# A change to a kernel

A Trainium2 kernel in Tile. Each change is traced through the code before it is run; then its result is given, and at the end why.

## The inputs

From the reference program:

~~~python
D_MODEL = 1024
BATCH = 1
SEQ = 2048
DEPTH = 1
DN_HEADS = 4
DN_HEAD_DIM = 128
DN_WIDTH = DN_HEADS * DN_HEAD_DIM
DN_QKV_WIDTH = 3 * DN_WIDTH
DN_CONV = 4
DN_CHUNK = 64
SWA_HEADS = 8
SWA_KV_HEADS = 2
SWA_HEAD_DIM = 64
SWA_GROUP = SWA_HEADS // SWA_KV_HEADS
SWA_WIDTH = SWA_HEADS * SWA_HEAD_DIM
SWA_KV_WIDTH = SWA_KV_HEADS * SWA_HEAD_DIM
WINDOW = 128
SWA_BLOCK = 128
REL_BUCKETS = 32
REL_MAX_DIST = 128
N_BRANCHES = 2
D_FF = ((8 * D_MODEL // 3 + 255) // 256) * 256
D_IN = DN_QKV_WIDTH + DN_WIDTH + 2 * DN_HEADS + SWA_WIDTH + 2 * SWA_KV_WIDTH + N_BRANCHES * D_MODEL
EPS = 1e-6
kernel_name = "hybrid_gdn_swa_gated_merge"
_drawn_inputs = setup_inputs
def setup_inputs(seed: int = 0) -> dict:
    key = jax.random.key(seed)
    ks = jax.random.split(key, 20)
    f32 = jnp.float32
    L = DEPTH
    def nrm(k, shape, scale):
        return jax.random.normal(k, shape, f32) * scale
    dt = jnp.exp(jax.random.uniform(ks[5], (L, DN_HEADS), f32, math.log(1e-3), math.log(1e-1)))
    return {
        "x": nrm(ks[0], (BATCH, SEQ, D_MODEL), 1.0),
        "attn_norm": 1.0 + nrm(ks[1], (L, D_MODEL), 0.02),
        "w_in": nrm(ks[2], (L, D_MODEL, D_IN), D_MODEL ** -0.5),
        "dn_conv": nrm(ks[3], (L, DN_CONV, DN_QKV_WIDTH), DN_CONV ** -0.5),
        "dn_a_log": jnp.log(jax.random.uniform(ks[4], (L, DN_HEADS), f32, 1.0, 16.0)),
        "dn_dt_bias": dt + jnp.log(-jnp.expm1(-dt)),
        "dn_out_norm": 1.0 + nrm(ks[6], (L, DN_HEAD_DIM), 0.02),
        "swa_q_norm": 1.0 + nrm(ks[7], (L, SWA_HEAD_DIM), 0.02),
        "swa_k_norm": 1.0 + nrm(ks[8], (L, SWA_HEAD_DIM), 0.02),
        "swa_sinks": nrm(ks[9], (L, SWA_HEADS), 0.5),
        "rel_bias": nrm(ks[10], (REL_BUCKETS, SWA_HEADS), 0.1),
        "w_branch_dn": nrm(ks[11], (L, DN_WIDTH, D_MODEL), DN_WIDTH ** -0.5),
        "w_branch_swa": nrm(ks[12], (L, SWA_WIDTH, D_MODEL), SWA_WIDTH ** -0.5),
        "w_out": nrm(ks[13], (L, D_MODEL, D_MODEL), D_MODEL ** -0.5),
        "ffn_norm": 1.0 + nrm(ks[14], (L, D_MODEL), 0.02),
        "w_gate": nrm(ks[15], (L, D_MODEL, D_FF), D_MODEL ** -0.5),
        "w_up": nrm(ks[16], (L, D_MODEL, D_FF), D_MODEL ** -0.5),
        "w_down": nrm(ks[17], (L, D_FF, D_MODEL), D_FF ** -0.5),
    }
def setup_inputs(seed=0):
    import zlib
    import numpy as np
    out = dict(_drawn_inputs(seed))
    spreads = {}
    factors = {'attn_norm': 4.384,
     'dn_out_norm': 8.0,
     'swa_q_norm': 8.0,
     'swa_k_norm': 8.0,
     'swa_sinks': 200.0,
     'rel_bias': 24.277,
     'ffn_norm': 13.859}
    for name, (base, spread) in spreads.items():
        noise = np.random.default_rng([zlib.crc32(name.encode()), seed]).standard_normal(out[name].shape)
        drawn = base * np.exp(spread * noise) if base else spread * noise
        out[name] = __import__('jax').numpy.asarray(drawn.astype(out[name].dtype))
    for name, factor in factors.items():
        out[name] = (out[name] * factor).astype(out[name].dtype)
    return out
~~~

## The kernel

This version passes the check below.

~~~python
from contextlib import ExitStack
import numpy as np
import concourse.bass as bass
import concourse.tile as tile
from concourse import mybir
from concourse._compat import with_exitstack
F32 = mybir.dt.float32
F32R = mybir.dt.float32r
I32 = mybir.dt.int32
AF = mybir.ActivationFunctionType
ALU = mybir.AluOpType
AX = mybir.AxisListType
P = 128
S = 2048
D = 1024
KT = D // P
TB = 512
NT = TB // P
NB = S // TB
NH = 4
NQ = 8
DH = 64
DFF = 2816
NF = DFF // P
FSPLIT = (4, 4, 4, 4, 4, 2)
NU = 73
EPS = 1e-6
NEG = -1e30
C_ID, C_SL, C_U, C_BS, C_M16, C_M32, C_M64 = range(7)
C_BLK = 7
C_I16 = 8 * P
NCST = 8 * P + 16
KEYS = (
    [("dn", h, ty) for h in range(NH) for ty in range(4)] + [("sq", u) for u in range(4)]
    + [("g", m, a) for m in range(KT) for a in range(2)] + [("br", a, j) for a in range(2) for j in range(KT // 2)]
    + [("wo", hf, u) for hf in range(2) for u in range(4)]
    + [("up", f, a) for f in range(NF) for a in range(2)]
    + [("down", part, hf, u) for part in range(len(FSPLIT)) for hf in range(2) for u in range(FSPLIT[part] // 2)])
UNITS = {k: i for i, k in enumerate(KEYS)}
class Emitter:
    def __init__(self, ctx, tc, ins, out, nblocks):
        self.tc, self.nc, self.out = tc, tc.nc, out
        self.__dict__.update(ins)
        self.nblocks = nblocks
        pool = lambda name, bufs, **kw: ctx.enter_context(tc.tile_pool(name=name, bufs=bufs, **kw))
        self.cp = pool("const", 1)
        self.tp = pool("tiny", 2)
        self.wp = pool("w", 3)
        self.up = pool("u", NU)
        self.pacc = pool("acc", 4, space=bass.MemoryType.PSUM)
        self.paux = pool("aux", 4, space=bass.MemoryType.PSUM)
        self.nsub = 0
        self.pool_subs = 0
    def u(self, shape, dt=F32, name="u"):
        return self.up.tile([P] + list(shape), dt, name=name, tag="u")
    def pair(self, name):
        return [self.u([TB], F32R, name=name) for _ in range(2)]
    def tiny(self, shape, name, bufs=2):
        return self.tp.tile([P] + list(shape), F32, name=name, tag=name, bufs=bufs)
    def acc(self):
        return self.pacc.tile([P, TB], F32, name="acc", tag="acc")
    def aux(self):
        return self.paux.tile([P, TB], F32, name="aux", tag="aux")
    def weights(self, key, a):
        nc = self.nc
        n = a * 264 if key[0] == "skv" else 1024
        src = self.w_skv[key[1]] if key[0] == "skv" else self.w_all[UNITS[key]]
        raw = self.wp.tile([P, 1056], F32, name="wraw", tag="wraw")
        nc.sync.dma_start(out=raw[:, :n], in_=src)
        hl = []
        for j in range(2):
            hi = self.wp.tile([P, 528], F32R, name="whi", tag="whi", bufs=5)
            lo = self.wp.tile([P, 528], F32R, name="wlo", tag="wlo", bufs=5)
            r = raw[:, j * n // 2:(j + 1) * n // 2]
            nc.scalar.activation(hi[:, :n // 2], r, AF.Copy)
            self.nsub += 1
            eng = nc.gpsimd if self.pool_subs and self.nsub % self.pool_subs == 0 else nc.vector
            eng.tensor_tensor(out=lo[:, :n // 2], in0=r, in1=hi[:, :n // 2], op=ALU.subtract)
            hl.append([t[:, :n // 2].rearrange("p (a m) -> p a m", a=a // 2) for t in (hi, lo)])
        h = a // 2
        return lambda k: (hl[k // h][0][:, k % h], hl[k // h][1][:, k % h])
    def mm3(self, ps, lh, ll, rh, rl, first, last):
        mm = self.nc.tensor.matmul
        mm(ps, lh, rh, start=first, stop=False)
        mm(ps, lh, rl, start=False, stop=False)
        mm(ps, ll, rh, start=False, stop=last)
    def chan_gemm(self, ps, w, acts, k0=0):
        n = len(acts)
        for k, a in enumerate(acts):
            self.mm3(ps, *w(k0 + k), a[0], a[1], k == 0, k == n - 1)
            if k % 2 == 1:
                yield
    def tok_mm(self, ps, a, ts, wk, first, last):
        mm = self.nc.tensor.matmul
        mm(ps, a[0][:, ts], wk[0], start=first, stop=False)
        mm(ps, a[1][:, ts], wk[0], start=False, stop=False)
        mm(ps, a[0][:, ts], wk[1], start=False, stop=last)
    def rsqrt(self, y, x, t):
        v = self.nc.vector
        yi, xi = y.bitcast(I32), x.bitcast(I32)
        v.tensor_scalar(out=yi, in0=xi, scalar1=1, scalar2=None, op0=ALU.logical_shift_right)
        v.tensor_scalar(out=yi, in0=yi, scalar1=-1.0, scalar2=float(0x5F3759DF), op0=ALU.mult, op1=ALU.add)
        for _ in range(3):
            v.tensor_tensor(out=t, in0=y, in1=y, op=ALU.mult)
            v.scalar_tensor_tensor(out=t, in0=t, scalar=-0.5, in1=x, op0=ALU.mult, op1=ALU.mult)
            v.scalar_tensor_tensor(out=y, in0=t, scalar=1.5, in1=y, op0=ALU.add, op1=ALU.mult)
    def setup(self):
        nc, cp = self.nc, self.cp
        self.c = cp.tile([P, NCST], F32, name="cst_sb")
        nc.scalar.dma_start(out=self.c, in_=self.cst)
        cm = lambda i: self.c[:, i * P:(i + 1) * P]
        self.ident = cm(C_ID)
        self.sl, self.um, self.bs = cm(C_SL), cm(C_U), cm(C_BS)
        self.mlev = [cm(C_M16), cm(C_M32), cm(C_M64)]
        self.i16 = self.c[:, C_I16:C_I16 + 16]
        self.blk = cp.tile([P, P], F32R, name="blk")
        nc.scalar.activation(self.blk, cm(C_BLK), AF.Copy)
        self.g1 = cp.tile([P, KT], F32, name="g1")
        self.g2 = cp.tile([P, KT], F32, name="g2")
        self.cw = cp.tile([P, 12, 4], F32, name="cw")
        self.og = cp.tile([P, 1], F32, name="og")
        self.qkg = cp.tile([P, 2], F32, name="qkg")
        self.hp = cp.tile([P, 2, NH], F32, name="hp")
        self.snk = cp.tile([P, NQ], F32, name="snk")
        nc.scalar.dma_start(out=self.g1, in_=self.attn_norm)
        nc.scalar.dma_start(out=self.g2, in_=self.ffn_norm)
        nc.scalar.dma_start(out=self.cw, in_=self.conv)
        nc.scalar.dma_start(out=self.og, in_=self.out_gain)
        nc.scalar.dma_start(out=self.qkg, in_=self.qk_gain)
        nc.scalar.dma_start(out=self.hp, in_=self.head_par.partition_broadcast(P))
        nc.scalar.dma_start(out=self.snk, in_=self.sinks.partition_broadcast(P))
        nc.vector.tensor_scalar(out=self.og, in0=self.og, scalar1=0.5, scalar2=None, op0=ALU.mult)
        self.qg = cp.tile([P, 1], F32, name="qg")
        nc.vector.scalar_tensor_tensor(out=self.qg, in0=self.qkg[:, 0:1], scalar=DH ** -0.5,
                                       in1=self.qkg[:, 1:2], op0=ALU.mult, op1=ALU.mult)
        self.nea = cp.tile([P, NH], F32, name="nea")
        nc.scalar.activation(self.nea, self.hp[:, 0], AF.Exp)
        nc.vector.tensor_scalar(out=self.nea, in0=self.nea, scalar1=-1.0, scalar2=None, op0=ALU.mult)
        self.ccar = cp.tile([P, 12, 3], F32, name="ccar")
        nc.vector.memset(self.ccar, 0.0)
        self.state = cp.tile([P, NH, P], F32, name="state")
        nc.vector.memset(self.state, 0.0)
        self.kcar = cp.tile([P, 2, 2, P], F32R, name="kcar")
        self.vcar = cp.tile([P, P], F32, name="vcar")
        rb = self.u([8], name="rb")
        nc.scalar.dma_start(out=rb[0:33, :], in_=self.rel_bias)
        oh = self.u([384], name="oh")
        nc.scalar.dma_start(out=oh[0:33, :], in_=self.onehot)
        ps = self.aux()
        nc.tensor.matmul(ps[0:8, 0:384], rb[0:33, :], oh[0:33, :], start=True, stop=True)
        tab = self.u([384], name="tab")
        nc.vector.tensor_copy(out=tab[0:8, :], in_=ps[0:8, 0:384])
        anti = self.u([P], name="anti")
        nc.scalar.dma_start(out=anti, in_=self.flip)
        self.bias = cp.tile([P, NQ, 2 * P], F32, name="bias")
        bt = [self.u([2, 2 * P], name="bt") for _ in range(4)]
        for h in range(NQ):
            row = tab[h:h + 1, :]
            src = bass.AP(tensor=row.tensor, offset=row.offset, ap=[list(row.ap[0]), [1, P], [1, 2 * P]])
            nc.scalar.dma_start(out=bt[h // 2][:, h % 2, :], in_=src)
        for i in range(4):
            ps = self.aux()
            nc.tensor.matmul(ps, anti, bt[i], start=True, stop=True)
            nc.scalar.activation(self.bias[:, 2 * i:2 * i + 2, :], ps, AF.Copy)
    def norm_stats(self, xs, xns, nm):
        nc, v = self.nc, self.nc.vector
        for t in range(NT):
            st = self.tiny([4], nm, bufs=4)
            for hf in range(2):
                jk = self.u([TB], name="jk")
                nc.scalar.activation(jk, xs[t][hf], AF.Square, accum_out=st[:, hf:hf + 1])
            v.tensor_tensor(out=st[:, 0:1], in0=st[:, 0:1], in1=st[:, 1:2], op=ALU.add)
            v.tensor_scalar(out=st[:, 0:1], in0=st[:, 0:1], scalar1=1.0 / D, scalar2=EPS, op0=ALU.mult, op1=ALU.add)
            self.rsqrt(st[:, 1:2], st[:, 0:1], st[:, 2:3])
            for hf in range(2):
                v.tensor_scalar(out=xns[t][hf], in0=xs[t][hf], scalar1=st[:, 1:2], scalar2=None, op0=ALU.mult)
            yield
    def norm_T(self, xns, gain):
        nc = self.nc
        hs = []
        for k in range(KT):
            ps = self.aux()
            for t in range(NT):
                nc.tensor.transpose(ps[:, t * P:(t + 1) * P], xns[t][k // 4][:, (k % 4) * P:(k % 4 + 1) * P], self.ident)
            h = self.pair("h")
            g = gain[:, k:k + 1]
            nc.scalar.activation(h[0], ps, AF.Copy, scale=g)
            nc.vector.scalar_tensor_tensor(out=h[1], in0=ps, scalar=g, in1=h[0], op0=ALU.mult, op1=ALU.subtract)
            hs.append(h)
            yield
        return hs
    def load_x(self, b):
        xs = []
        for t in range(NT):
            r = slice(b * TB + t * P, b * TB + (t + 1) * P)
            xt = [self.u([TB], name="x") for _ in range(2)]
            for hf in range(2):
                self.nc.scalar.dma_start(out=xt[hf], in_=self.x[r, hf * TB:(hf + 1) * TB])
            xs.append(xt)
        return xs
    def norm1(self, b):
        xs = self.load_x(b)
        yield from self.norm_stats(xs, xs, "st1")
        return (yield from self.norm_T(xs, self.g1))
    def skv(self, b, hs):
        nc, v = self.nc, self.nc.vector
        r = type("R", (), {})()
        accs = [self.acc() for _ in range(NT)]
        for half in range(2):
            w = self.weights(("skv", half), 4)
            for j in range(2):
                for t in range(NT):
                    for k in range(2 * j, 2 * j + 2):
                        self.tok_mm(accs[t][:, 0:264], hs[half * 4 + k], slice(t * P, (t + 1) * P), w(k),
                                    half == 0 and k == 0, half == 1 and k == 3)
                yield
        kr = self.u([NT, 2, DH], name="kr")
        vt = self.u([NT, P], name="vt")
        ba = self.tiny([NT, 8], "ba")
        for t in range(NT):
            nc.scalar.activation(ba[:, t], accs[t][:, 256:264], AF.Copy)
            nc.scalar.activation(kr[:, t].rearrange("p a d -> p (a d)"), accs[t][:, 0:128], AF.Copy)
            v.tensor_copy(out=vt[:, t], in_=accs[t][:, 128:256])
        r.vt = vt
        yield
        ksq = self.u([NT, 2, DH], name="ksq")
        nc.scalar.activation(ksq, kr, AF.Square)
        st = self.tiny([3, NT * 2], "kst")
        v.tensor_reduce(out=st[:, 0], in_=ksq.rearrange("p t a d -> p (t a) d"), axis=AX.X, op=ALU.add)
        v.tensor_scalar(out=st[:, 0], in0=st[:, 0], scalar1=1.0 / DH, scalar2=EPS, op0=ALU.mult, op1=ALU.add)
        self.rsqrt(st[:, 1], st[:, 0], st[:, 2])
        yield
        r.kth, r.ktl = [], []
        for a in range(2):
            kn = self.u([NT, 2, DH], name="kn")
            rs = st[:, 1].rearrange("p (t a) -> p t a", a=2)[:, :, a].unsqueeze(2).broadcast_to([P, NT, DH])
            for d in range(2):
                v.tensor_tensor(out=kn[:, :, d], in0=kr[:, :, a], in1=rs, op=ALU.mult)
            ps = self.aux()
            for t in range(NT):
                nc.tensor.transpose(ps[:, t * P:(t + 1) * P], kn[:, t].rearrange("p e d -> p (e d)"), self.ident)
            kh, kl = self.pair("kt")
            nc.scalar.activation(kh, ps, AF.Copy)
            v.tensor_tensor(out=kl, in0=ps, in1=kh, op=ALU.subtract)
            r.kth.append(kh)
            r.ktl.append(kl)
        yield
        N16 = [P, NT, NH]
        be = self.tiny([NT, NH], "be")
        nc.scalar.activation(be, ba[:, :, 0:4], AF.Tanh, scale=0.5)
        v.tensor_scalar(out=be, in0=be, scalar1=0.5, scalar2=0.5, op0=ALU.mult, op1=ALU.add)
        w = self.tiny([4, NT, NH], "spw")
        xa, uu, zz, rr = (w[:, i] for i in range(4))
        v.tensor_tensor(out=xa, in0=ba[:, :, 4:8], in1=self.hp[:, 1].unsqueeze(1).broadcast_to(N16), op=ALU.add)
        v.scalar_tensor_tensor(out=uu, in0=xa, scalar=-1.0, in1=xa, op0=ALU.mult, op1=ALU.min)
        nc.scalar.activation(uu, uu, AF.Exp)
        v.tensor_scalar(out=zz, in0=uu, scalar1=2.0, scalar2=None, op0=ALU.add)
        v.reciprocal(out=zz, in_=zz)
        v.tensor_tensor(out=zz, in0=zz, in1=uu, op=ALU.mult)
        v.tensor_tensor(out=uu, in0=zz, in1=zz, op=ALU.mult)
        v.tensor_scalar(out=rr, in0=uu, scalar1=2.0 / 15, scalar2=2.0 / 13, op0=ALU.mult, op1=ALU.add)
        for n in (11, 9, 7, 5, 3, 1):
            v.tensor_tensor(out=rr, in0=rr, in1=uu, op=ALU.mult)
            v.tensor_scalar(out=rr, in0=rr, scalar1=2.0 / n, scalar2=None, op0=ALU.add)
        v.tensor_tensor(out=rr, in0=rr, in1=zz, op=ALU.mult)
        v.scalar_tensor_tensor(out=rr, in0=xa, scalar=0.0, in1=rr, op0=ALU.max, op1=ALU.add)
        g = self.tiny([NH, NT], "g")
        v.tensor_tensor(out=g, in0=rr.rearrange("p t h -> p h t"),
                        in1=self.nea.unsqueeze(2).broadcast_to([P, NH, NT]), op=ALU.mult)
        bt = self.tiny([NH, NT], "beta")
        v.tensor_copy(out=bt, in_=be.rearrange("p t h -> p h t"))
        ps = self.aux()
        gf = g.rearrange("p h t -> p (h t)")
        nc.tensor.matmul(ps[:, 0:16], self.um, gf, start=True, stop=True)
        nc.tensor.matmul(ps[:, 16:32], self.sl, gf, start=True, stop=True)
        eg = self.tiny([4, NH, NT], "eg")
        egf = eg.rearrange("p a h t -> p a (h t)")
        nc.scalar.activation(egf[:, 0:2], ps[:, 0:32].rearrange("p (a n) -> p a n", a=2), AF.Exp)
        v.tensor_tensor(out=egf[:, 2], in0=egf[:, 0], in1=egf[:, 1], op=ALU.mult)
        v.tensor_scalar(out=egf[:, 3], in0=egf[:, 0], scalar1=-1.0, scalar2=None, op0=ALU.mult)
        r.g, r.beta, r.eg = g, bt, eg
        yield
        return r
    def sq(self, b, hs):
        nc, v = self.nc, self.nc.vector
        accs = [self.acc() for _ in range(NT)]
        for u in range(4):
            w = self.weights(("sq", u), 2)
            for t in range(NT):
                for k in range(2):
                    self.tok_mm(accs[t], hs[u * 2 + k], slice(t * P, (t + 1) * P), w(k),
                                u == 0 and k == 0, u == 3 and k == 1)
                yield
        self.qt = [self.u([NQ, DH], name="qr") for _ in range(NT)]
        st = self.tiny([3, NT * NQ], "qst")
        for t in range(NT):
            nc.scalar.activation(self.qt[t].rearrange("p h d -> p (h d)"), accs[t], AF.Copy)
            qs = self.u([NQ, DH], name="qs")
            nc.scalar.activation(qs, self.qt[t], AF.Square)
            v.tensor_reduce(out=st[:, 0, t * NQ:(t + 1) * NQ], in_=qs, axis=AX.X, op=ALU.add)
            yield
        v.tensor_scalar(out=st[:, 0], in0=st[:, 0], scalar1=1.0 / DH, scalar2=EPS, op0=ALU.mult, op1=ALU.add)
        self.rsqrt(st[:, 1], st[:, 0], st[:, 2])
        for t in range(NT):
            rs = st[:, 1, t * NQ:(t + 1) * NQ].unsqueeze(2).broadcast_to([P, NQ, DH])
            v.tensor_tensor(out=self.qt[t], in0=self.qt[t], in1=rs, op=ALU.mult)
        yield
    def swa_tile(self, b, t, ys):
        nc, v = self.nc, self.nc.vector
        first = b == 0 and t == 0
        qn = self.qt[t]
        qT = [self.u([4, P], F32R, name="qT") for _ in range(2)]
        ps = self.aux().rearrange("p (h q) -> p h q", h=4)
        for hp in range(4):
            nc.tensor.transpose(ps[:, hp], qn[:, 2 * hp:2 * hp + 2].rearrange("p a d -> p (a d)"), self.ident)
        half = (slice(0, 64), slice(64, 128))
        for e in range(2):
            x, y = half[e], half[1 - e]
            nc.scalar.activation(qT[e][x], ps[x], AF.Copy, scale=self.qg[x])
            v.scalar_tensor_tensor(out=qT[e][y], in0=ps[x], scalar=self.qg[x], in1=qT[e][x],
                                   op0=ALU.mult, op1=ALU.subtract)
        yield
        blocks = [1] if first else [0, 1]
        pts = []
        for a in range(2):
            Ls = []
            st = self.tiny([4, 4], "ast")
            mx, den, nm, es = (st[:, i] for i in range(4))
            cs = slice(P, 2 * P) if first else slice(0, 2 * P)
            for e in range(2):
                ps = self.aux().rearrange("p (h k) -> p h k", h=2)
                L = self.u([2, 2 * P], name="L")
                Ls.append(L)
                for i in range(2):
                    for kb in blocks:
                        o = ps[:, i, kb * P:(kb + 1) * P]
                        kh, kl = self.keys(t, kb, a)
                        q, x = qT[e][:, a * 2 + i], half[e]
                        nc.tensor.matmul(o, q, kh, start=True, stop=False)
                        nc.tensor.matmul(o, q[x], kl[x], start=False, stop=True)
                for i in range(2):
                    h = 2 * i + e
                    v.tensor_tensor_reduce(out=L[:, i, cs], in0=ps[:, i, cs], in1=self.bias[:, a * 4 + h, cs],
                                           op0=ALU.add, op1=ALU.max, scale=1.0, scalar=-3e38,
                                           accum_out=mx[:, h:h + 1])
            yield
            sk = self.snk[:, a * 4:(a + 1) * 4]
            v.tensor_tensor(out=mx, in0=mx, in1=sk, op=ALU.max)
            v.tensor_scalar(out=nm, in0=mx, scalar1=-1.0, scalar2=None, op0=ALU.mult)
            v.tensor_tensor(out=es, in0=sk, in1=mx, op=ALU.subtract)
            nc.scalar.activation(es, es, AF.Exp)
            for h in range(4):
                L = Ls[h % 2][:, h // 2, cs]
                nc.scalar.activation(L, L, AF.Exp, bias=nm[:, h:h + 1], accum_out=den[:, h:h + 1])
            yield
            v.tensor_tensor(out=den, in0=den, in1=es, op=ALU.add)
            v.reciprocal(out=den, in_=den)
            for h in range(4):
                L = Ls[h % 2][:, h // 2, cs]
                v.tensor_scalar(out=L, in0=L, scalar1=den[:, h:h + 1], scalar2=None, op0=ALU.mult)
            yield
            pT = {}
            for kb in blocks:
                pT[kb] = self.u([4 * P], name="pT")
                ps = self.aux()
                for h in range(4):
                    nc.tensor.transpose(ps[:, h * P:(h + 1) * P], Ls[h % 2][:, h // 2, kb * P:(kb + 1) * P], self.ident)
                if kb:
                    nc.scalar.activation(pT[kb], ps, AF.Copy)
                else:
                    v.tensor_copy(out=pT[kb], in_=ps)
            pts.append(pT)
            yield
        ps = self.aux()
        for kb in blocks:
            for a in range(2):
                vv = self.vcar if (kb == 0 and t == 0) else self.kv.vt[:, t - 1 + kb]
                nc.tensor.matmul(ps[a * 64:(a + 1) * 64], vv[:, a * DH:(a + 1) * DH], pts[a][kb],
                                 start=kb == blocks[0], stop=kb == 1)
        for g in range(4):
            (nc.scalar.copy if g % 2 else v.tensor_copy)(out=ys[g][:, t * P:(t + 1) * P], in_=ps[:, g * P:(g + 1) * P])
        yield
    def keys(self, t, kb, a):
        j = t - 1 + kb
        if j < 0:
            return self.kcar[:, 0, a], self.kcar[:, 1, a]
        ks = slice(j * P, (j + 1) * P)
        return self.kv.kth[a][:, ks], self.kv.ktl[a][:, ks]
    def swa(self, b, ys):
        for t in range(NT):
            yield from self.swa_tile(b, t, ys)
        gp = self.nc.gpsimd
        for a in range(2):
            gp.tensor_copy(out=self.kcar[:, 0, a], in_=self.kv.kth[a][:, 3 * P:])
            gp.tensor_copy(out=self.kcar[:, 1, a], in_=self.kv.ktl[a][:, 3 * P:])
        gp.tensor_copy(out=self.vcar, in_=self.kv.vt[:, 3])
    def dn_proj(self, hs, hd):
        nc, v, gp = self.nc, self.nc.vector, self.nc.gpsimd
        r = type("R", (), {})()
        self.dn[hd] = r
        r.st = st = self.tiny([10, NT], "dst", bufs=6)
        r.s2 = []
        for ty in range(3):
            ch = hd * 3 + ty
            w = self.weights(("dn", hd, ty), 8)
            ps = self.acc()
            yield from self.chan_gemm(ps, w, hs)
            xr = self.u([TB + 4], name="xr")
            gp.tensor_copy(out=xr[:, 0:3], in_=self.ccar[:, ch])
            nc.scalar.activation(xr[:, 3:3 + TB], ps, AF.Copy)
            gp.tensor_copy(out=self.ccar[:, ch], in_=xr[:, TB:TB + 3])
            cv = self.u([TB], name="cv")
            nc.scalar.activation(cv, ps, AF.Copy, scale=self.cw[:, ch, 3:4])
            for j in range(3):
                v.scalar_tensor_tensor(out=cv, in0=xr[:, j:j + TB], scalar=self.cw[:, ch, j:j + 1],
                                       in1=cv, op0=ALU.mult, op1=ALU.add)
            th = self.u([TB], name="th")
            nc.scalar.activation(th, cv, AF.Tanh, scale=0.5)
            v.scalar_tensor_tensor(out=cv, in0=th, scalar=1.0, in1=cv, op0=ALU.add, op1=ALU.mult)
            r.s2.append(cv)
            yield
            ps = self.aux()
            for c in range(NT):
                nc.tensor.transpose(ps[:, c * P:(c + 1) * P], cv[:, c * P:(c + 1) * P], self.ident)
            pv = ps.rearrange("p (c d) -> p c d", c=NT)
            if ty < 2:
                jk = self.u([NT, P], name="jk")
                for c in range(NT):
                    nc.scalar.activation(jk[:, c], pv[:, c], AF.Square, accum_out=st[:, ty, c:c + 1])
            if ty == 1:
                x2, y2, t2 = st[:, 0:2], st[:, 2:4], st[:, 6:8]
                v.tensor_scalar(out=x2, in0=x2, scalar1=4 * EPS, scalar2=None, op0=ALU.add)
                self.rsqrt(y2, x2, t2)
                v.scalar_tensor_tensor(out=st[:, 4], in0=st[:, 1], scalar=0.5, in1=st[:, 3],
                                       op0=ALU.mult, op1=ALU.mult)
                v.tensor_tensor(out=t2, in0=y2, in1=y2, op=ALU.mult)
                v.tensor_tensor(out=st[:, 1], in0=st[:, 7], in1=self.kv.beta[:, hd], op=ALU.mult)
                v.tensor_tensor(out=st[:, 5], in0=st[:, 1], in1=self.kv.eg[:, 1, hd], op=ALU.mult)
                v.tensor_scalar(out=st[:, 0], in0=st[:, 6], scalar1=1.0 / (P * P), scalar2=None, op0=ALU.mult)
                v.tensor_scalar(out=st[:, 2], in0=st[:, 2], scalar1=P ** -0.5, scalar2=None, op0=ALU.mult)
                r.kd = self.u([NT, P], name="kd")
                v.tensor_tensor(out=r.kd, in0=pv, in1=st[:, 5].unsqueeze(2).broadcast_to([P, NT, P]), op=ALU.mult)
            if ty == 2:
                r.vb = self.u([NT, P], name="vb")
                v.tensor_tensor(out=r.vb, in0=pv, in1=st[:, 4].unsqueeze(2).broadcast_to([P, NT, P]), op=ALU.mult)
                r.s2.pop()
            yield
    def dn_z(self, hs, hd):
        nc, v = self.nc, self.nc.vector
        w = self.weights(("dn", hd, 3), 8)
        ps = self.acc()
        yield from self.chan_gemm(ps, w, hs)
        gz = self.u([TB], name="gz")
        nc.scalar.activation(gz, ps, AF.Tanh, scale=0.5)
        v.scalar_tensor_tensor(out=gz, in0=gz, scalar=1.0, in1=ps, op0=ALU.add, op1=ALU.mult)
        self.dn[hd].gz = gz
    def dn_core(self, hd, ys):
        nc, v, gp = self.nc, self.nc.vector, self.nc.gpsimd
        r = self.dn[hd]
        st = r.st
        q2, k2 = r.s2
        eg = self.kv.eg[:, :, hd]
        bc4 = lambda m: m.unsqueeze(1).broadcast_to([P, NT, P])
        gu = self.u([NT, P], name="gu")
        gp.tensor_tensor(out=gu, in0=bc4(self.um),
                         in1=self.kv.g[:, hd].unsqueeze(2).broadcast_to([P, NT, P]), op=ALU.mult)
        ps = self.aux()
        nc.tensor.matmul(ps, self.sl, gu, start=True, stop=True)
        em = self.u([NT, P], name="em")
        nc.scalar.activation(em.rearrange("p c n -> p (c n)"), ps, AF.Exp)
        gp.tensor_tensor(out=em, in0=em, in1=bc4(self.um), op=ALU.mult)
        yield
        B = self.u([NT, P], name="B")
        QE = self.u([NT, P], name="QE")
        for dst, src in ((B, k2), (QE, q2)):
            ps = self.aux()
            for c in range(NT):
                cs = slice(c * P, (c + 1) * P)
                nc.tensor.matmul(ps[:, cs], k2[:, cs], src[:, cs], start=True, stop=True)
            for c in range(NT):
                v.scalar_tensor_tensor(out=dst[:, c], in0=ps[:, c * P:(c + 1) * P], scalar=st[:, 1, c:c + 1],
                                       in1=em[:, c], op0=ALU.mult, op1=ALU.mult)
            yield
        rr = self.tiny([NT, 16], "rr")
        tmp = self.tiny([NT, 15], "rtmp")
        v.tensor_copy(out=rr, in_=self.i16.unsqueeze(1).broadcast_to([P, NT, 16]))
        bm = self.u([NT, 8, 16], name="bm")
        v.tensor_tensor(out=bm.rearrange("p c a b -> p c (a b)"), in0=B, in1=bc4(self.bs), op=ALU.mult)
        bc = self.tiny([NT, 16], "bc")
        v.tensor_reduce(out=bc, in_=bm.rearrange("p c a b -> p c b a"), axis=AX.X, op=ALU.add)
        bch = self.tp.tile([P, 2, NT, 16], F32R, name="bch", tag="bch")
        v.tensor_copy(out=bch[:, 0], in_=bc)
        v.tensor_tensor(out=bch[:, 1], in0=bc, in1=bch[:, 0], op=ALU.subtract)
        yield
        bbs = []
        for c2 in range(2):
            ps = self.aux()
            for q in range(2):
                e = self.u([2, 16, 16], F32R, name="be")
                gp.tensor_tensor(out=e, in0=bch[:, q, 2 * c2:2 * c2 + 2].unsqueeze(2).broadcast_to([P, 2, 16, 16]),
                                 in1=self.i16.unsqueeze(1).unsqueeze(3).broadcast_to([P, 2, 16, 16]), op=ALU.mult)
                nc.tensor.matmul(ps, self.blk, e, start=q == 0, stop=q == 1)
            bb = self.u([2, 16, 16], name="bb")
            nc.scalar.activation(bb.rearrange("p c a b -> p (c a b)"), ps, AF.Copy)
            bbs.append(bb)
            yield
        for k in range(15):
            n = 15 - k
            for c2 in range(2):
                v.tensor_tensor(out=tmp[:, 2 * c2:2 * c2 + 2, 0:n], in0=bbs[c2][:, :, k, k + 1:],
                                in1=rr[:, 2 * c2:2 * c2 + 2, k:k + 1].broadcast_to([P, 2, n]), op=ALU.mult)
            v.tensor_tensor(out=rr[:, :, k + 1:], in0=rr[:, :, k + 1:], in1=tmp[:, :, 0:n], op=ALU.subtract)
            if k % 5 == 4:
                yield
        R = self.u([NT, P], name="R")
        T = self.u([NT, P], name="T")
        v.tensor_tensor(out=R.rearrange("p c (a b) -> p c a b", a=8),
                        in0=rr.unsqueeze(2).broadcast_to([P, NT, 8, 16]),
                        in1=self.blk.bitcast(F32).rearrange("p (a b) -> p a b", a=8).unsqueeze(1).broadcast_to([P, NT, 8, 16]),
                        op=ALU.mult)
        ps = self.aux()
        for c in range(NT):
            nc.tensor.transpose(ps[:, c * P:(c + 1) * P], R[:, c], self.ident)
        nc.scalar.activation(T.rearrange("p c n -> p (c n)"), ps, AF.Copy)
        yield
        Rf, Tf = (z.rearrange("p c n -> p (c n)") for z in (R, T))
        for lev in range(3):
            W = self.u([NT, P], name="W")
            bl = self.u([NT, P], name="bl")
            gp.tensor_tensor(out=bl, in0=B, in1=bc4(self.mlev[lev]), op=ALU.mult)
            ps = self.aux()
            for c in range(NT):
                nc.tensor.matmul(ps[:, c * P:(c + 1) * P], bl[:, c], T[:, c], start=True, stop=True)
            nc.scalar.activation(W.rearrange("p c n -> p (c n)"), ps, AF.Copy)
            yield
            pr = self.aux()
            for c in range(NT):
                nc.tensor.matmul(pr[:, c * P:(c + 1) * P], W[:, c], R[:, c], start=True, stop=True)
            if lev < 2:
                pt = self.aux()
                for c in range(NT):
                    nc.tensor.matmul(pt[:, c * P:(c + 1) * P], R[:, c], W[:, c], start=True, stop=True)
            v.tensor_tensor(out=Rf, in0=Rf, in1=pr, op=ALU.subtract)
            if lev < 2:
                v.tensor_tensor(out=Tf, in0=Tf, in1=pt, op=ALU.subtract)
            yield
        O = self.u([NT, P], name="O")
        S_ = self.state[:, hd]
        for c in range(NT):
            cs = slice(c * P, (c + 1) * P)
            ps = self.aux().rearrange("p (a n) -> p a n", a=4)
            nc.tensor.matmul(ps[:, 0], k2[:, cs], S_, start=True, stop=True)
            nc.tensor.matmul(ps[:, 1], q2[:, cs], S_, start=True, stop=True)
            v.scalar_tensor_tensor(out=r.vb[:, c], in0=ps[:, 0], scalar=eg[:, 3, c:c + 1],
                                   in1=r.vb[:, c], op0=ALU.mult, op1=ALU.add)
            nc.scalar.activation(O[:, c], ps[:, 1], AF.Copy, scale=eg[:, 0, c:c + 1])
            yield
            pw = self.aux()
            nc.tensor.matmul(pw[:, 0:P], R[:, c], r.vb[:, c], start=True, stop=True)
            w = self.tp.tile([P, P], F32, name="wv", tag="wv", bufs=4)
            nc.scalar.activation(w, pw[:, 0:P], AF.Copy)
            yield
            pn = self.aux().rearrange("p (a n) -> p a n", a=4)
            nc.tensor.matmul(pn[:, 0], r.kd[:, c], w, start=True, stop=True)
            nc.tensor.matmul(pn[:, 1], QE[:, c], w, start=True, stop=True)
            v.scalar_tensor_tensor(out=S_, in0=S_, scalar=eg[:, 2, c:c + 1], in1=pn[:, 0],
                                   op0=ALU.mult, op1=ALU.add)
            v.tensor_tensor(out=O[:, c], in0=O[:, c], in1=pn[:, 1], op=ALU.add)
            yield
        jk = self.u([NT, P], name="jk")
        for c in range(NT):
            nc.scalar.activation(jk[:, c], O[:, c], AF.Square, accum_out=st[:, 6, c:c + 1])
        v.tensor_tensor(out=st[:, 6], in0=st[:, 6], in1=st[:, 0], op=ALU.mult)
        v.tensor_scalar(out=st[:, 6], in0=st[:, 6], scalar1=EPS, scalar2=None, op0=ALU.add)
        self.rsqrt(st[:, 7], st[:, 6], st[:, 8])
        v.tensor_tensor(out=st[:, 7], in0=st[:, 7], in1=st[:, 2], op=ALU.mult)
        yield
        v.tensor_tensor(out=O, in0=O, in1=st[:, 7].unsqueeze(2).broadcast_to([P, NT, P]), op=ALU.mult)
        ps = self.aux()
        for c in range(NT):
            nc.tensor.transpose(ps[:, c * P:(c + 1) * P], O[:, c], self.ident)
        while not hasattr(r, "gz"):
            yield
        yf = r.gz
        v.scalar_tensor_tensor(out=yf, in0=ps, scalar=self.og, in1=r.gz, op0=ALU.mult, op1=ALU.mult)
        y = self.pair("ydn")
        nc.scalar.activation(y[0], yf, AF.Copy)
        v.tensor_tensor(out=y[1], in0=yf, in1=y[0], op=ALU.subtract)
        ys[hd] = y
        yield
    def gates(self, hs, ysw, m):
        nc, v = self.nc, self.nc.vector
        G = [self.u([TB], name="G") for _ in range(2)]
        for a in range(2):
            w = self.weights(("g", m, a), 8)
            ps = self.acc()
            yield from self.chan_gemm(ps, w, hs)
            nc.scalar.activation(G[a], ps, AF.Tanh, scale=0.5)
        if m % 2 == 0:
            self.wbr = self.weights(("br", 1, m // 2), 8)
        ps = self.acc()
        yield from self.chan_gemm(ps, self.wbr, ysw, k0=4 * (m % 2))
        v.scalar_tensor_tensor(out=G[1], in0=G[1], scalar=1.0, in1=ps, op0=ALU.add, op1=ALU.mult)
        self.G[m] = G
    def merge(self, ydn, m):
        nc, v = self.nc, self.nc.vector
        G = self.G.pop(m)
        if m % 2 == 0:
            self.wbr = self.weights(("br", 0, m // 2), 8)
        ps = self.acc()
        yield from self.chan_gemm(ps, self.wbr, ydn, k0=4 * (m % 2))
        v.scalar_tensor_tensor(out=G[0], in0=G[0], scalar=1.0, in1=ps, op0=ALU.add, op1=ALU.mult)
        v.tensor_tensor(out=G[0], in0=G[0], in1=G[1], op=ALU.add)
        mt = self.pair("mt")
        nc.scalar.activation(mt[0], G[0], AF.Copy, scale=0.5)
        v.scalar_tensor_tensor(out=mt[1], in0=G[0], scalar=0.5, in1=mt[0], op0=ALU.mult, op1=ALU.subtract)
        self.mt[m] = mt
    def tok_gemm(self, key, acts, consume):
        n = len(acts)
        for half in range(2):
            accs = [self.acc() for _ in range(NT)]
            for u in range(n // 2):
                w = self.weights(key + (half, u), 2)
                for t in range(NT):
                    for k in range(2):
                        self.tok_mm(accs[t], acts[u * 2 + k], slice(t * P, (t + 1) * P), w(k),
                                    u == 0 and k == 0, u == n // 2 - 1 and k == 1)
                    yield
            for t in range(NT):
                consume(half, t, accs[t])
    def ffn_up(self, hs, f):
        nc, v = self.nc, self.nc.vector
        w = self.weights(("up", f, 0), 8)
        pg = self.acc()
        yield from self.chan_gemm(pg, w, hs)
        th = self.u([TB], name="th")
        nc.scalar.activation(th, pg, AF.Tanh, scale=0.5)
        v.scalar_tensor_tensor(out=th, in0=th, scalar=1.0, in1=pg, op0=ALU.add, op1=ALU.mult)
        w = self.weights(("up", f, 1), 8)
        pu = self.acc()
        yield from self.chan_gemm(pu, w, hs)
        v.tensor_tensor(out=th, in0=th, in1=pu, op=ALU.mult)
        a = self.pair("a")
        nc.scalar.activation(a[0], th, AF.Copy, scale=0.5)
        v.scalar_tensor_tensor(out=a[1], in0=th, scalar=0.5, in1=a[0], op0=ALU.mult, op1=ALU.subtract)
        return a
    def split(self, f):
        hl = self.pair("sp")
        self.nc.scalar.activation(hl[0], f, AF.Copy)
        self.nc.vector.tensor_tensor(out=hl[1], in0=f, in1=hl[0], op=ALU.subtract)
        return hl
    def swa_start(self, b, hs):
        self.kv = yield from self.skv(b, hs)
        yield from self.sq(b, hs)
        self.ysw = [self.u([TB], name="ysw") for _ in range(4)]
        return self.swa(b, self.ysw)
    def mixer(self, b, hs, swa):
        self.dn, self.G, self.mt = {}, {}, {}
        ydn = {}
        sides = [[swa, R_SWA, 0.0]] if swa else []
        def dense():
            for hd in range(NH):
                yield from self.dn_proj(hs, hd)
                sides.append([self.dn_core(hd, ydn), R_CORE, 0.0])
                if hd:
                    yield from self.dn_z(hs, hd - 1)
            yield from self.dn_z(hs, NH - 1)
            ysw = [self.split(f) for f in self.ysw]
            del self.ysw
            for m in range(KT):
                yield from self.gates(hs, ysw, m)
        weave(dense(), sides)
        yd = [ydn[h] for h in range(NH)]
        for m in range(KT):
            run(self.merge(yd, m))
    def block(self, b, hs, swa):
        nc, v = self.nc, self.nc.vector
        self.pool_subs = 2
        self.mixer(b, hs, swa)
        del hs
        nxt = None
        more = b + 1 < self.nblocks
        x1 = self.load_x(b)
        if more:
            nxt = run(self.norm1(b + 1))
        def addx(half, t, ps):
            v.tensor_tensor(out=x1[t][half], in0=x1[t][half], in1=ps, op=ALU.add)
        run(self.tok_gemm(("wo",), [self.mt.pop(m) for m in range(KT)], addx))
        xns = [[self.u([TB], name="xn") for _ in range(2)] for _ in range(NT)]
        run(self.norm_stats(x1, xns, "st2"))
        h2 = run(self.norm_T(xns, self.g2))
        del xns
        sides = []
        if more:
            swa = run(self.swa_start(b + 1, nxt))
            sides.append([swa, R_FSWA, 0.0])
        def ffn():
            f = 0
            for part, nf in enumerate(FSPLIT):
                acts = []
                for _ in range(nf):
                    acts.append((yield from self.ffn_up(h2, f)))
                    f += 1
                last = part == len(FSPLIT) - 1
                def addf(half, t, ps):
                    addx(half, t, ps)
                    if last:
                        r = slice(b * TB + t * P, b * TB + (t + 1) * P)
                        nc.scalar.dma_start(out=self.out[r, half * TB:(half + 1) * TB], in_=x1[t][half])
                yield from self.tok_gemm(("down", part), acts, addf)
        weave(ffn(), sides)
        return nxt
R_SWA = 0.5
R_CORE = 0.6
R_FSWA = 0.2
def run(g):
    while True:
        try:
            next(g)
        except StopIteration as e:
            return e.value
def weave(dense, sides):
    def step():
        for s in list(sides):
            s[2] += s[1]
            while s[2] >= 1 and s in sides:
                s[2] -= 1
                try:
                    next(s[0])
                except StopIteration:
                    sides.remove(s)
    for _ in dense:
        step()
    while sides:
        step()
@with_exitstack
def layer(ctx: ExitStack, tc: tile.TileContext, ins, out, nblocks=NB):
    e = Emitter(ctx, tc, ins, out, nblocks)
    e.setup()
    hs = run(e.norm1(0))
    swa = run(e.swa_start(0, hs))
    for b in range(nblocks):
        hs = e.block(b, hs, swa if b == 0 else None)
def shape_consts():
    j = np.arange(P)[:, None]
    i = np.arange(P)[None, :]
    blk = (i // 16) == (j // 16)
    mats = [i == j, j > i, j <= i, blk & (j < i)]
    for b in (16, 32, 64):
        mats.append((i // (2 * b) == j // (2 * b)) & ((j // b) % 2 == 0) & ((i // b) % 2 == 1))
    mats.append(blk)
    cst = np.concatenate([m.astype(np.float32) for m in mats] + [(j % 16 == np.arange(16)[None, :]).astype(np.float32)], axis=1)
    flip = (i == P - 1 - j).astype(np.float32)
    dist = 255 - np.arange(384)
    n = np.maximum(dist, 0)
    nf = np.maximum(n, 1).astype(np.float32)
    large = 16 + (np.log(nf / np.float32(16)) / np.float32(np.log(8.0)) * np.float32(16)).astype(np.int32)
    bucket = np.where(n < 16, n, np.minimum(large, 31))
    ok = (dist >= 0) & (dist < 128)
    oh = np.zeros((33, 384), np.float32)
    oh[bucket[ok], np.nonzero(ok)[0]] = 1.0
    oh[32, ~ok] = NEG
    return cst, flip, oh
def layout(inputs):
    g = {k: np.asarray(v) for k, v in inputs.items()}
    w = g["w_in"][0]
    def chan(mat, cols):
        return mat[:, cols].reshape(-1, P, len(cols)).transpose(1, 0, 2)
    def toks(mat, half, rows):
        m = mat[rows, half * 512:(half + 1) * 512]
        return m.reshape(-1, P, 512).transpose(1, 0, 2)
    rng = lambda a, n=P: np.arange(a, a + n)
    skv_cols = np.concatenate([rng(2568), rng(2696), rng(2048, 8)])
    w_skv = w[:, skv_cols].reshape(2, 4, P, 264).transpose(0, 2, 1, 3).reshape(2, P, 1056)
    wa, wb = g["w_branch_dn"][0], g["w_branch_swa"][0]
    wb = wb[np.concatenate([rng((kv * 4 + q) * DH, DH) for q in range(4) for kv in range(2)])]
    wg, wu, wd = g["w_gate"][0], g["w_up"][0], g["w_down"][0]
    def unit(kind, *i):
        if kind == "dn":
            return chan(w, rng((0, 512, 1024, 1536)[i[1]] + i[0] * P))
        if kind == "sq":
            return w[i[0] * 256:(i[0] + 1) * 256, 2056:2568].reshape(2, P, 512).transpose(1, 0, 2)
        if kind == "g":
            return chan(w, rng(2824 + i[1] * D + i[0] * P))
        if kind == "br":
            return np.concatenate([chan((wa, wb)[i[0]], rng((2 * i[1] + e) * P)) for e in range(2)], axis=1)
        if kind == "wo":
            return toks(g["w_out"][0], i[0], rng(i[1] * 256, 256))
        if kind == "up":
            return chan((wg, wu)[i[1]], rng(i[0] * P))
        f0 = sum(FSPLIT[:i[0]]) + 2 * i[2]
        return toks(wd, i[1], rng(f0 * P, 256))
    w_all = np.ascontiguousarray(np.stack([np.ascontiguousarray(unit(*k)).reshape(P, 1024) for k in KEYS]))
    cst, flip, oh = shape_consts()
    col = lambda v: np.ascontiguousarray(v.reshape(KT, P).T)
    conv = g["dn_conv"][0].reshape(4, 3, NH, P).transpose(3, 2, 1, 0).reshape(P, 12, 4)
    dup = lambda v: np.concatenate([v, v])[:, None]
    rb = np.concatenate([g["rel_bias"], np.ones((1, NQ), np.float32)])
    return {
        "x": g["x"][0], "w_skv": np.ascontiguousarray(w_skv), "w_all": w_all, "cst": cst, "flip": flip,
        "onehot": oh, "attn_norm": col(g["attn_norm"][0]), "ffn_norm": col(g["ffn_norm"][0]),
        "conv": np.ascontiguousarray(conv), "out_gain": g["dn_out_norm"][0][:, None].copy(),
        "qk_gain": np.concatenate([dup(g["swa_q_norm"][0]), dup(g["swa_k_norm"][0])], axis=1),
        "head_par": np.stack([g["dn_a_log"][0], g["dn_dt_bias"][0]]), "sinks": g["swa_sinks"][0],
        "rel_bias": np.ascontiguousarray(rb),
    }
_ORDER = ["x", "w_skv", "w_all", "cst", "flip", "onehot", "attn_norm", "ffn_norm", "conv", "out_gain",
          "qk_gain", "head_par", "sinks", "rel_bias"]
def kernel(**inputs):
    import concourse.bacc as _bacc
    import concourse.tile as _tile
    from concourse.bass_utils import run_bass_kernel_spmd as _run
    nc = _bacc.Bacc("TRN2", target_bir_lowering=False, num_devices=1)
    arrays, args = {}, {}
    host = layout(inputs)
    for name in _ORDER:
        a = np.ascontiguousarray(host[name])
        arrays[f"in_{name}"] = a
        args[name] = nc.dram_tensor(f"in_{name}", a.shape, mybir.dt.from_np(a.dtype), kind="ExternalInput").ap()
    out = nc.dram_tensor("out_0", (S, D), F32, kind="ExternalOutput").ap()
    with _tile.TileContext(nc) as tc:
        layer(tc, args, out)
    r = _run(nc, [arrays], core_ids=[0])
    return r.results[0]["out_0"].reshape(1, S, D)
~~~

## The check

Each version is built for the chip and then run in the instruction-level simulator with its race detector on. The run must end, and the outputs must be finite and agree with the reference within bounds. A version can fail by a data race, a semaphore race, a deadlock, NaN or inf, wrong values, a read of memory that it has not written, or a refusal by the build. The simulator fills memory that was never written with NaN and refuses most reads of bytes that still belong to an earlier tile. Tile gives a tile its slot at its first write; tiles of one tag take their slots in the order in which the code first writes them, while other ready work may be reordered; a deadlock over slots is found when the kernel is built.

## Change 1, to the kernel above

~~~diff
--- before.py
+++ after.py
@@ -23,7 +23,9 @@
 DFF = 2816
 NF = DFF // P
 FSPLIT = (4, 4, 4, 4, 4, 2)
-NU = 73
+NU = 64
+ND = 5
+HB = 4
 EPS = 1e-6
 NEG = -1e30
 C_ID, C_SL, C_U, C_BS, C_M16, C_M32, C_M64 = range(7)
@@ -47,12 +49,16 @@
         self.tp = pool("tiny", 2)
         self.wp = pool("w", 3)
         self.up = pool("u", NU)
+        self.dp = pool("d", ND)
+        self.bp = pool("b", 1)
         self.pacc = pool("acc", 4, space=bass.MemoryType.PSUM)
         self.paux = pool("aux", 4, space=bass.MemoryType.PSUM)
         self.nsub = 0
         self.pool_subs = 0
     def u(self, shape, dt=F32, name="u"):
         return self.up.tile([P] + list(shape), dt, name=name, tag="u")
+    def d(self, shape, dt=F32, name="d"):
+        return self.dp.tile([P] + list(shape), dt, name=name, tag="d")
     def pair(self, name):
         return [self.u([TB], F32R, name=name) for _ in range(2)]
     def tiny(self, shape, name, bufs=2):
@@ -69,8 +75,8 @@
         nc.sync.dma_start(out=raw[:, :n], in_=src)
         hl = []
         for j in range(2):
-            hi = self.wp.tile([P, 528], F32R, name="whi", tag="whi", bufs=5)
-            lo = self.wp.tile([P, 528], F32R, name="wlo", tag="wlo", bufs=5)
+            hi = self.wp.tile([P, 528], F32R, name="whi", tag="whi", bufs=HB)
+            lo = self.wp.tile([P, 528], F32R, name="wlo", tag="wlo", bufs=HB)
             r = raw[:, j * n // 2:(j + 1) * n // 2]
             nc.scalar.activation(hi[:, :n // 2], r, AF.Copy)
             self.nsub += 1
@@ -405,7 +411,7 @@
             w = self.weights(("dn", hd, ty), 8)
             ps = self.acc()
             yield from self.chan_gemm(ps, w, hs)
-            xr = self.u([TB + 4], name="xr")
+            xr = self.d([TB + 4], name="xr")
             gp.tensor_copy(out=xr[:, 0:3], in_=self.ccar[:, ch])
             nc.scalar.activation(xr[:, 3:3 + TB], ps, AF.Copy)
             gp.tensor_copy(out=self.ccar[:, ch], in_=xr[:, TB:TB + 3])
@@ -414,7 +420,7 @@
             for j in range(3):
                 v.scalar_tensor_tensor(out=cv, in0=xr[:, j:j + TB], scalar=self.cw[:, ch, j:j + 1],
                                        in1=cv, op0=ALU.mult, op1=ALU.add)
-            th = self.u([TB], name="th")
+            th = self.d([TB], name="th")
             nc.scalar.activation(th, cv, AF.Tanh, scale=0.5)
             v.scalar_tensor_tensor(out=cv, in0=th, scalar=1.0, in1=cv, op0=ALU.add, op1=ALU.mult)
             r.s2.append(cv)
@@ -424,7 +430,7 @@
                 nc.tensor.transpose(ps[:, c * P:(c + 1) * P], cv[:, c * P:(c + 1) * P], self.ident)
             pv = ps.rearrange("p (c d) -> p c d", c=NT)
             if ty < 2:
-                jk = self.u([NT, P], name="jk")
+                jk = self.d([NT, P], name="jk")
                 for c in range(NT):
                     nc.scalar.activation(jk[:, c], pv[:, c], AF.Square, accum_out=st[:, ty, c:c + 1])
             if ty == 1:
@@ -492,25 +498,27 @@
         v.tensor_copy(out=bch[:, 0], in_=bc)
         v.tensor_tensor(out=bch[:, 1], in0=bc, in1=bch[:, 0], op=ALU.subtract)
         yield
-        bbs = []
+        be = []
+        for q in range(2):
+            e = self.bp.tile([P, NT, 16, 16], F32R, name="be", tag="be", bufs=2)
+            gp.tensor_tensor(out=e, in0=bch[:, q].unsqueeze(2).broadcast_to([P, NT, 16, 16]),
+                             in1=self.i16.unsqueeze(1).unsqueeze(3).broadcast_to([P, NT, 16, 16]), op=ALU.mult)
+            be.append(e)
+        bb = self.bp.tile([P, NT, 16, 16], F32, name="bb", tag="bb", bufs=1)
+        yield
         for c2 in range(2):
             ps = self.aux()
+            sl = slice(2 * c2, 2 * c2 + 2)
             for q in range(2):
-                e = self.u([2, 16, 16], F32R, name="be")
-                gp.tensor_tensor(out=e, in0=bch[:, q, 2 * c2:2 * c2 + 2].unsqueeze(2).broadcast_to([P, 2, 16, 16]),
-                                 in1=self.i16.unsqueeze(1).unsqueeze(3).broadcast_to([P, 2, 16, 16]), op=ALU.mult)
-                nc.tensor.matmul(ps, self.blk, e, start=q == 0, stop=q == 1)
-            bb = self.u([2, 16, 16], name="bb")
-            nc.scalar.activation(bb.rearrange("p c a b -> p (c a b)"), ps, AF.Copy)
-            bbs.append(bb)
-            yield
+                nc.tensor.matmul(ps, self.blk, be[q][:, sl], start=q == 0, stop=q == 1)
+            nc.scalar.activation(bb[:, sl].rearrange("p c a b -> p (c a b)"), ps, AF.Copy)
+        yield
         for k in range(15):
             n = 15 - k
-            for c2 in range(2):
-                v.tensor_tensor(out=tmp[:, 2 * c2:2 * c2 + 2, 0:n], in0=bbs[c2][:, :, k, k + 1:],
-                                in1=rr[:, 2 * c2:2 * c2 + 2, k:k + 1].broadcast_to([P, 2, n]), op=ALU.mult)
+            v.tensor_tensor(out=tmp[:, :, 0:n], in0=bb[:, :, k, k + 1:], in1=rr[:, :, k:k + 1].broadcast_to([P, NT, n]),
+                            op=ALU.mult)
             v.tensor_tensor(out=rr[:, :, k + 1:], in0=rr[:, :, k + 1:], in1=tmp[:, :, 0:n], op=ALU.subtract)
-            if k % 5 == 4:
+            if k % 4 == 3:
                 yield
         R = self.u([NT, P], name="R")
         T = self.u([NT, P], name="T")
@@ -588,6 +596,11 @@
         v.tensor_tensor(out=y[1], in0=yf, in1=y[0], op=ALU.subtract)
         ys[hd] = y
         yield
+    def dn_cores(self, ys):
+        for hd in range(NH):
+            while hd not in self.dn or not hasattr(self.dn[hd], "vb"):
+                yield
+            yield from self.dn_core(hd, ys)
     def gates(self, hs, ysw, m):
         nc, v = self.nc, self.nc.vector
         G = [self.u([TB], name="G") for _ in range(2)]
@@ -659,16 +672,25 @@
         ydn = {}
         sides = [[swa, R_SWA, 0.0]] if swa else []
         def dense():
-            for hd in range(NH):
-                yield from self.dn_proj(hs, hd)
-                sides.append([self.dn_core(hd, ydn), R_CORE, 0.0])
-                if hd:
-                    yield from self.dn_z(hs, hd - 1)
-            yield from self.dn_z(hs, NH - 1)
+            yield from self.dn_proj(hs, 0)
+            sides.append([self.dn_cores(ydn), R_CORE, 0.0])
+            yield from self.dn_proj(hs, 1)
+            yield from self.dn_z(hs, 0)
+            while any(x[0] is swa for x in sides):
+                yield
             ysw = [self.split(f) for f in self.ysw]
             del self.ysw
-            for m in range(KT):
+            m = 0
+            for hd in range(2, NH):
+                for _ in range(GATES_AT):
+                    yield from self.gates(hs, ysw, m)
+                    m += 1
+                yield from self.dn_proj(hs, hd)
+                yield from self.dn_z(hs, hd - 1)
+            yield from self.dn_z(hs, NH - 1)
+            while m < KT:
                 yield from self.gates(hs, ysw, m)
+                m += 1
         weave(dense(), sides)
         yd = [ydn[h] for h in range(NH)]
         for m in range(KT):
@@ -710,8 +732,9 @@
                 yield from self.tok_gemm(("down", part), acts, addf)
         weave(ffn(), sides)
         return nxt
-R_SWA = 0.5
-R_CORE = 0.6
+R_SWA = 0.8
+R_CORE = 0.8
+GATES_AT = 2
 R_FSWA = 0.2
 def run(g):
     while True:
~~~

### Trace

1. Hunks in order.
 - `NU` 73→64, with `ND = 5` and `HB = 4` added.
 - New SBUF pools `d` (tag "d") and `b` (tags "be", "bb").
 - `whi`/`wlo` go from 5 slots to 4 each.
 - In `dn_proj`, `xr`, `th` and `jk` move from tag "u" to tag "d".
 - In `dn_core`, two per-half `e` tiles and two `bb` tiles become two full `be` tiles and one full `bb`; the 15-step loop handles four chunks in one operation; yields move.
 - New `dn_cores` runs the four cores in series.
 - `dense()` is reordered: it waits for `swa`, then splits `ysw`, and gates are interleaved two at a time between projections.
 - `R_SWA` and `R_CORE` become 0.8.

2. Space per partition. The widest old "u" tile was `xr`, 516 floats = 2064 B (2080 if rounded to 32). The remaining widest is 512 floats = 2048 B. Old: 73*2080 = 151840, plus whi/wlo 10*2112 = 21120, total 172960. New: 64*2048 = 131072, plus d 5*2080 = 10400, plus be 2*4096 and bb 4096 = 12288, plus whi/wlo 8*2112 = 16896, total 170656. That is 2304 B less than the passing version. PSUM pools are unchanged, so space closes.

3. Do four `whi` slots suffice? Each `weights` call takes two. The long-lived one is `self.wbr`, whose second half is read at `k0=4*(m%2)` with m odd. At m=1 the order is g(1,0), g(1,1), then wbr's second half. When g(1,1) is written, wbr half 0 was last read at m=0 and both g(1,0) halves were last read in their own gemm. Live: one wbr half plus two g(1,1) halves, 3 of 4. With `GATES_AT = 2` the pairs (0,1), (2,3), then 4..7 never have a `dn_proj` between an even m and its odd partner. In `merge`, the odd m loads no weights. Closed.

4. Tag "d": only `dn_proj` writes it, and each tile's last access precedes the next `ty`. `xr` ends at the third tap, `th` at the next vector line, `jk` at its ScalarE writes. Five slots cannot cycle.

5. New `be`: `out=e` is [128,4,16,16], in0 `bch[:, q].unsqueeze(2)` broadcast to that shape, in1 `i16` broadcast on both sides. These have three free dims, as the old two-chunk form had. GpSimd touches SBUF only. `be[q][:, sl]` is 2*256 = 512 contiguous columns, one bank, `start` on q=0 and `stop` on q=1. c2=0 fills `bb[:, 0:2]` and c2=1 fills `bb[:, 2:4]`, so all 1024 elements are written before the loop. `sl` is a local name; `self.sl` is read as an attribute elsewhere.

6. The loop: k=0 reads `bb[:, :, 0, 1:]`, n=15; k=7 has n=8; k=14 has n=1. `tmp` is [4,15]. The arithmetic per chunk equals the old two halves. The one `bb` slot is refilled only by the next core, after all 15 reads, because `dn_cores` is serial.

7. Can `dn_cores` start a core on a half-built `r`? `vb` is assigned under `ty == 2`, then `r.s2.pop()` runs, then the yield. A side runs only at a yield, so `q2, k2 = r.s2` sees exactly two. `self.dn[0]` exists before the side is appended. The `gz` wait: head 0 gets it after `dn_proj(1)`, head 3 after `dn_z(NH - 1)`. None of these waits on a core, and remaining sides drain after dense. Closed.

8. The wait `any(x[0] is swa for x in sides)`: in block 0 each yield advances swa by 0.8 until StopIteration removes it. In later blocks `swa` is None and no entry matches; there `weave(ffn(), sides)` drained it in the previous block. So every `ysw` column is written before `split`.

9. Tag "u" in the mixer. Block 0 before the wait: hs 16, kv 5, swa about 12, two heads at 5, core 6, one `cv`: about 50. Later, core yields total 30, about 38 dense steps each; gates are 12 steps, projections 18, z 4. Core 3 runs about steps 114–152 of 166. During its merge levels: hs 16, split ysw 8, ydn 6, head 5, core 6, G 10: 51. Near its end G is 14 and the core holds 3: 52. Even a lag of one head adds fewer than 10. Fits.

10. Tag "u" between mixer and FFN: mt 16, x1 8, next x 8, next h 16, junk: about 50. Then x1 8, nxt 16, xn 8, h2 16: 48. `swa_start` on a base of 40 adds about ten. Fits.

11. Tag "u" in the FFN with swa beside it, unchanged code but nine fewer slots. Base: h2 16 + x1 8 + nxt 16 + kv 5 = 45. `R_FSWA` 0.2 gives one swa call per five dense yields, ten calls per tile; a four-wide FFN part is 32 + 16 = 48 yields. Does any first write find 64 live tiles?
 - Tile 0, call 6 at yield 30: qt 3, pT 2, L 2 = 7, acts 6 + th 1: 59.
 - Tile 1, call 15 at 75: qt 2, ysw 4, qT 2, L 2, first pT 1 = 11, acts 6: 62.
 - Tile 1, call 16 at 80: qt 2, ysw 4, pT 2, new L 2 = 10 (each qT is last read by the matmuls ahead of its L write), acts 6, th 1: 45+10+7 = 62.
 - After it, `pair("a")` gives 45+10+9 = 64, exactly the pool.
 - Tile 2, yield 128: qt 1, ysw 4, qT 2, pT 2 = 9, acts and th 9: 63. Call 26 at 130: 9 + 8: 62.
 - Tile 3, call 36 at 180: 8 + 8: 61.

12. Step 11 touches the limit but never needs a 65th. Every slot reused there belongs to a tile whose last access is earlier in the code, so no wait points forward. The second pT pairs fall at yields 45, 95, 145 and 195, where acts are half consumed or gone, so they stay lower.

13. Remaining: `dst` has 6 slots against at most 4 heads; `eg`, `g`, `beta` are rewritten only after the mixer. An `aux` tile held during the `gz` wait is one of four, and `dn_z` uses `acc`. State and `ccar` are per head, so reordering keeps values.

14. Weighing: no fault is found. The riskiest access is the second tile of `pair("a")` after yield 80, which fills slot 64 of 64; it closes because both qT tiles were last read by the matmuls of call 16 just before it. The remaining risk is a miscount by one there, which would be a slot deadlock at build. The forecast is a pass.

Verdict before the run: it passes the check (chance of passing: 86 in 100).

### Result

The version passed the check.

## Why change 1 passed

A near version read memory that it had not written, or went out of bounds:

~~~text
RuntimeError: Attempt to read data for sbuf tensor ysw_701 (id: 121) accessed memory that's potentially conflicting with
  - bt_123 (line 59, id: 29)
~~~

From that version to this one:

~~~diff
--- before.py
+++ after.py
@@ -677,4 +677,6 @@
             yield from self.dn_proj(hs, 1)
             yield from self.dn_z(hs, 0)
+            while any(x[0] is swa for x in sides):
+                yield
             ysw = [self.split(f) for f in self.ysw]
             del self.ysw
@@ -731,5 +733,5 @@
         weave(ffn(), sides)
         return nxt
-R_SWA = 0.5
+R_SWA = 0.8
 R_CORE = 0.8
 GATES_AT = 2
~~~

The likeliest break is the early split: `ysw = [self.split(f) for f in self.ysw]` now runs after two `dn_proj` and one `dn_z`, while swa still fills `ysw` tile by tile. The line that keeps it right is `while any(x[0] is swa for x in sides): yield`.

Recount for block 0: `dn_proj` yields 18 times and `dn_z` 4, so 40 dense yields precede the wait. `swa_tile` yields 10 times, so swa needs 40 calls plus one to end. At the near version's 0.5, 40 yields give 20 calls: only tiles 0 and 1 have stored their columns, and the split reads all 512. The unwritten columns still hold the setup tile `bt`, which shares tag "u"; the message names exactly `ysw` and `bt`. `weave` is Python order, so the read is issued before the missing writes and nothing can wait for them.

At 0.8 alone, 40 yields would give about 32 calls, still too few (not run); the wait supplies the rest.

In the kernel before the change, the split followed four projections and four `dn_z`: 88 yields at 0.5 give 44 calls. That count, above the 41 needed, alone protected it. Later blocks drain swa in `weave(ffn(), sides)`. The rule is the check's: no read before its write in program order.

On a chip. No chip run of this version is shown, and a pass in the simulator leaves that open.

The trace in hindsight. The forecast was right. Step 8 decided it, naming the wait and the reason that every `ysw` column is written; step 14 put the riskiest access elsewhere, at slot 64.

Step 9, "gates are 12 steps": chunks of 8, 8 and 4 operands yield 4+4+2 = 10. Step 9, "Core 3 runs about steps 114–152 of 166": `dense()` has 72+16+80 = 168 yields, plus about 12 of waiting in block 0, so about 180 there. `dn_cores` enters only after 18 yields, so in later blocks core 3 starts near 132 and ends near 168. In block 0 core 2 first waits for `gz` from `dn_z(hs, 2)`, so core 3 starts near 138 and ends near 175.

The space sum of step 2, the 64 of step 11 at `pair("a")`, and step 12 agree on recount. The pass settles the slot doubt over 64 buffers and the four `whi`/`wlo` slots at build.

To carry over. When a consumer is moved earlier among interleaved Python generators, count the yields before it against the calls the producer needs, or find the line that waits for the producer to finish.
